# A change to a kernel

A Trainium2 kernel in Tile. Each change is traced through the code before it is run; then its result is given, and at the end why.

## The inputs

From the reference program:

~~~python
D_MODEL = 1024
BATCH = 1
SEQ = 1024
DEPTH = 1
EXPAND = 2
D_MIX = EXPAND * D_MODEL
RET_WIDTH = D_MIX // 2
MLA_WIDTH = D_MIX - RET_WIDTH
RET_V_DIM = 128
RET_QK_DIM = 64
RET_HEADS = RET_WIDTH // RET_V_DIM
MLA_V = 128
MLA_NOPE = 64
MLA_ROPE = 32
MLA_HEADS = MLA_WIDTH // MLA_V
Q_LORA = 384
KV_LORA = 256
CHUNK = 128
Q_BLOCK = 128
ROPE_BASE = 10000.0
EPS = 1e-6
SPLIT_SIZES = (
    RET_HEADS * RET_QK_DIM,
    RET_HEADS * RET_QK_DIM,
    RET_WIDTH,
    RET_WIDTH,
    Q_LORA,
    KV_LORA,
    MLA_ROPE,
    MLA_WIDTH,
)
D_IN = sum(SPLIT_SIZES)
kernel_name = "hybrid_retention_mla_block"
_drawn_inputs = setup_inputs
def setup_inputs(seed: int = 0) -> dict:
    key = jax.random.key(seed)
    ks = jax.random.split(key, 24)
    f32 = jnp.float32
    def nrm(k, shape, scale):
        return jax.random.normal(k, shape, f32) * scale
    def gain(k, shape):
        return 1.0 + 0.02 * jax.random.normal(k, shape, f32)
    x = jax.random.normal(ks[0], (BATCH, SEQ, D_MODEL), f32)
    c = jax.random.normal(ks[1], (BATCH, D_MODEL), f32)
    offsets = jax.random.randint(ks[2], (BATCH, 1), 0, 4096, dtype=jnp.int32)
    positions = jnp.arange(SEQ, dtype=jnp.int32)[None, :] + offsets
    heads = np.arange(RET_HEADS, dtype=np.float32)
    base_logit = jnp.asarray(np.log(2.0 ** (5.0 + heads) - 1.0), f32)
    return {
        "x": x,
        "c": c,
        "positions": positions,
        "norm_w": gain(ks[3], (D_MODEL,)),
        "w_ada": nrm(ks[4], (D_MODEL, 3 * D_MODEL), 0.2 * D_MODEL ** -0.5),
        "b_ada": nrm(ks[5], (3 * D_MODEL,), 0.02),
        "w_in": nrm(ks[6], (D_MODEL, D_IN), D_MODEL ** -0.5),
        "ret_decay_logit_fwd": base_logit + 0.1 * jax.random.normal(ks[7], (RET_HEADS,), f32),
        "ret_decay_logit_bwd": base_logit + 0.1 * jax.random.normal(ks[8], (RET_HEADS,), f32),
        "ret_gn_w": gain(ks[9], (RET_HEADS, RET_V_DIM)),
        "q_norm_w": gain(ks[10], (Q_LORA,)),
        "w_uq": nrm(ks[11], (Q_LORA, MLA_HEADS * (MLA_NOPE + MLA_ROPE)), Q_LORA ** -0.5),
        "kv_norm_w": gain(ks[12], (KV_LORA,)),
        "w_ukv": nrm(ks[13], (KV_LORA, MLA_HEADS * (MLA_NOPE + MLA_V)), KV_LORA ** -0.5),
        "qn_nope_w": gain(ks[14], (MLA_NOPE,)),
        "qn_rope_w": gain(ks[15], (MLA_ROPE,)),
        "kn_nope_w": gain(ks[16], (MLA_NOPE,)),
        "kn_rope_w": gain(ks[17], (MLA_ROPE,)),
        "mla_out_norm_w": gain(ks[18], (MLA_WIDTH,)),
        "w_out": nrm(ks[19], (D_MIX, D_MODEL), D_MIX ** -0.5),
    }
def setup_inputs(seed=0):
    import zlib
    import numpy as np
    out = dict(_drawn_inputs(seed))
    spreads = {}
    factors = {'norm_w': 8.0,
     'b_ada': 3.923,
     'ret_gn_w': 8.0,
     'q_norm_w': 8.0,
     'kv_norm_w': 8.0,
     'qn_nope_w': 8.0,
     'qn_rope_w': 8.0,
     'kn_nope_w': 8.0,
     'kn_rope_w': 8.0,
     'mla_out_norm_w': 8.0}
    for name, (base, spread) in spreads.items():
        noise = np.random.default_rng([zlib.crc32(name.encode()), seed]).standard_normal(out[name].shape)
        drawn = base * np.exp(spread * noise) if base else spread * noise
        out[name] = __import__('jax').numpy.asarray(drawn.astype(out[name].dtype))
    for name, factor in factors.items():
        out[name] = (out[name] * factor).astype(out[name].dtype)
    return out
~~~

## The kernel

This version passes the check below.

~~~python
from contextlib import ExitStack
import numpy as np
import concourse.bass as bass
import concourse.tile as tile
from concourse import mybir
from concourse.masks import make_identity
F32 = mybir.dt.float32
F32R = mybir.dt.float32r
I32 = mybir.dt.int32
AF = mybir.ActivationFunctionType
ALU = mybir.AluOpType
AX = mybir.AxisListType
PSUM = bass.MemoryType.PSUM
DRAM = bass.MemoryType.DRAM
P = 128
D = 1024
S = 1024
KT = D // P
NT = S // P
H = 8
QL = 384
KL = 256
EPS = 1e-6
MAGIC = 12582912.0
def body(tc, I, O):
    nc = tc.nc
    V, A, G, T, SY = nc.vector, nc.scalar, nc.gpsimd, nc.tensor, nc.sync
    top = ExitStack()
    const = top.enter_context(tc.tile_pool(name="const", bufs=1))
    dram = top.enter_context(tc.tile_pool(name="dram", bufs=1, space=DRAM))
    def ctile(name, cols, dt=F32):
        return const.tile([P, cols], dt, name=name, tag=name)
    sm_in = ctile("small", SMALL_N)
    SY.dma_start(out=sm_in, in_=I["small"])
    pos_i = ctile("pos", NT, I32)
    A.dma_start(out=pos_i, in_=I["pos"])
    (c_sb, nw, bada, lgt, gnw, qnw, kvnw, qk96, rw, monw, rowc, invf, rel) = (
        sm_in[:, o:o + n] for o, n in SMALL.values())
    rel = rel.rearrange("p (a b) -> p a b", a=3)
    ident = ctile("ident", P)
    make_identity(nc, ident)
    ones = ctile("ones", 1)
    V.memset(ones, 1.0)
    neghalf = ctile("neghalf", 24)
    V.memset(neghalf, -0.5)
    epst = ctile("epst", 24)
    V.memset(epst, EPS)
    def rstd(out, ms, n):
        e = const.tile([P, 24], F32, name="rs_e", tag="rs_e", bufs=3)
        G.tensor_tensor(out=e[:, :n], in0=ms, in1=epst[:, :n], op=ALU.add)
        G.tensor_tensor(out=out, in0=e[:, :n], in1=neghalf[:, :n], op=ALU.pow)
    def mm3(out, lh, ll, rh, rl, first, last, **kw):
        T.matmul(out, lh, rh, start=first, stop=False, **kw)
        T.matmul(out, lh, rl, start=False, stop=False, **kw)
        T.matmul(out, ll, rh, start=False, stop=last, **kw)
    p_lat = None
    s_h = ExitStack()
    s_ring = ExitStack()
    p_h = s_h.enter_context(tc.tile_pool(name="ph", bufs=1, side="left", reuse_waits="tile"))
    p_ring = s_ring.enter_context(tc.tile_pool(name="ring", bufs=7, side="right", reuse_waits="tile"))
    def split(raw, shape, tag_h="wh", tag_l="wl", pool=None):
        pool = pool or p_ring
        n = raw.shape[1]
        hi = pool.tile([P, n], F32R, name=tag_h, tag=tag_h)
        lo = pool.tile([P, n], F32R, name=tag_l, tag=tag_l)
        A.copy(out=hi, in_=raw)
        G.tensor_tensor(out=lo, in0=raw, in1=hi, op=ALU.subtract)
        return hi.rearrange(*shape[0], **shape[1]), lo.rearrange(*shape[0], **shape[1])
    def wpage(src, n, k, pool=None, tag="wr", bufs=2):
        raw = (pool or p_ring).tile([P, n], F32, name="wr", tag=tag, bufs=bufs)
        SY.dma_start(out=raw, in_=src)
        return split(raw, (("p (k n) -> p k n",), {"k": k}))
    ps1 = ExitStack()
    pp = ps1.enter_context(tc.tile_pool(name="ps1", bufs=1, space=PSUM, reuse_waits="tile"))
    def acc(n=512):
        return pp.tile([P, n], F32, name="acc", tag="acc", bufs=NACC)
    def sm(n=512):
        return pp.tile([P, n], F32, name="sm", tag="sm", bufs=8 - NACC)
    hh = [p_h.tile([P, S], F32R, name=f"hh{k}", tag=f"hh{k}") for k in range(KT)]
    hl = [p_h.tile([P, S], F32R, name=f"hl{k}", tag=f"hl{k}") for k in range(KT)]
    modg = ctile("modg", KT)
    s_w = [None] * KT
    ts_ = lambda t: slice(t * P, (t + 1) * P)
    rts = ExitStack()
    p_rc = rts.enter_context(tc.tile_pool(name="rc", bufs=1, side="left", reuse_waits="tile"))
    st = ExitStack()
    p_st = st.enter_context(tc.tile_pool(name="start", bufs=1, side="left", reuse_waits="tile"))
    sc_col = ctile("sc_col", KT)
    A.activation(sc_col, c_sb, AF.Silu)
    sc = p_ring.tile([P, D], F32, name="sc", tag="wr", bufs=2)
    def bcast_row(dst, r):
        for half in range(2):
            ps = sm()
            for q in range(4):
                t = half * 4 + q
                T.matmul(ps[:, ts_(q)], r[:, t:t + 1].broadcast_to([P, P]), ident, start=True, stop=True)
            A.copy(out=dst[:, half * 512:(half + 1) * 512], in_=ps)
    bcast_row(sc, sc_col)
    xn = p_st.tile([P, KT, S], F32, name="xn", tag="xn")
    r_x = ctile("r_x", NT)
    msq = ctile("msq", NT)
    def wa_tile(f, pool, tag, bufs):
        wa = pool.tile([P, D], F32, name="wa", tag=tag, bufs=bufs)
        SY.dma_start(out=wa, in_=I["w_ada"][f])
        return wa
    ld = {}
    def load(*what):
        for kind, n in what:
            if kind == "s" or kind == "b":
                ld[kind, n] = wa_tile(n + (KT if kind == "s" else 0), p_st, "xw", XW)
            else:
                t_ = p_st.tile([P, D], F32, name="x", tag="xw", bufs=XW)
                SY.dma_start(out=t_, in_=I["x"][ts_(n)] if kind == "x" else I["w_ret"][0][n])
                ld[kind, n] = t_
    def x_tile(t, bank):
        x_ = ld["x", t]
        A.activation(xn[:, :, ts_(t)], x_.rearrange("p (a b) -> p a b", b=P), AF.Square, accum_out=msq[:, t:t + 1])
        V.tensor_scalar(out=msq[:, t:t + 1], in0=msq[:, t:t + 1], scalar1=1.0 / D, scalar2=EPS, op0=ALU.mult, op1=ALU.add)
        G.tensor_tensor(out=r_x[:, t:t + 1], in0=msq[:, t:t + 1], in1=neghalf[:, 0:1], op=ALU.pow)
        V.tensor_scalar(out=x_, in0=x_, scalar1=r_x[:, t:t + 1], scalar2=None, op0=ALU.mult)
        for z in range(2):
            ps = bank()
            for q in range(4):
                T.transpose(ps[:, ts_(q)], x_[:, ts_(4 * z + q)], ident)
            dst, src = xn[:, 4 * z:4 * z + 4, ts_(t)], ps.rearrange("p (a b) -> p a b", a=4)
            if z == 0:
                A.copy(out=dst, in_=src)
            else:
                V.tensor_copy(out=dst, in_=src)
    b1s = {}
    def modulation(k):
        wa_s, wa_b = ld["s", k], ld["b", k]
        mp = p_st.tile([P, 2], F32, name="mp", tag="mp", bufs=3)
        V.scalar_tensor_tensor(out=wa_s, in0=wa_s, scalar=1.0, in1=sc, op0=ALU.mult, op1=ALU.mult,
                               accum_out=mp[:, 0:1])
        if k < KV0:
            V.scalar_tensor_tensor(out=wa_b, in0=wa_b, scalar=1.0, in1=sc, op0=ALU.mult, op1=ALU.mult,
                                   accum_out=mp[:, 1:2])
        else:
            G.tensor_tensor(out=wa_b, in0=wa_b, in1=sc, op=ALU.mult)
            A.activation(wa_b, wa_b, AF.Copy, accum_out=mp[:, 1:2])
        b1 = p_st.tile([P, 3], F32, name="b1", tag="b1", bufs=3)
        V.tensor_scalar(out=b1[:, 0:1], in0=mp[:, 0:1], scalar1=bada[:, KT + k:KT + k + 1], scalar2=1.0,
                        op0=ALU.add, op1=ALU.add)
        V.tensor_tensor(out=b1[:, 1:2], in0=b1[:, 0:1], in1=nw[:, k:k + 1], op=ALU.mult)
        V.tensor_tensor(out=b1[:, 2:3], in0=mp[:, 1:2], in1=bada[:, k:k + 1], op=ALU.add)
        b1s[k] = b1
    def features(k, half):
        sl = slice(half * 512, half * 512 + 512)
        V.tensor_scalar(out=xn[:, k, sl], in0=xn[:, k, sl], scalar1=b1s[k][:, 1:2], scalar2=b1s[k][:, 2:3],
                        op0=ALU.mult, op1=ALU.add)
        A.copy(out=hh[k][:, sl], in_=xn[:, k, sl])
        V.tensor_tensor(out=hl[k][:, sl], in0=xn[:, k, sl], in1=hh[k][:, sl], op=ALU.subtract)
    w0, acc0 = [], []
    def w_page(j):
        w0.append(split(ld["w", j], (("p (k n) -> p k n",), {"k": 2})))
    def products(k, lo, hi):
        wh, wl = w0[k // 2]
        for t in range(lo, hi):
            mm3(acc0[t], hh[k][:, ts_(t)], hl[k][:, ts_(t)], wh[:, k % 2], wl[:, k % 2], k == 0, k == KT - 1)
    load(*(("x", t) for t in range(4)), ("s", 0), ("b", 0), ("w", 0), ("x", 4))
    nxt = [("s", 1), ("b", 1), ("x", 5), ("x", 6)]
    for t in range(4):
        x_tile(t, acc)
        load(nxt[t])
    modulation(0)
    load(("x", 7), ("s", 2))
    w_page(0)
    load(("b", 2))
    acc0 += [acc() for _ in range(4)]
    features(0, 0)
    products(0, 0, 4)
    x_tile(4, sm)
    load(("w", 1))
    modulation(1)
    load(("s", 3), ("b", 3))
    features(1, 0)
    products(1, 0, 4)
    for t in range(5, NT):
        x_tile(t, sm)
        load((("s", 4), ("b", 4), ("w", 2))[t - 5])
    acc0 += [sm() for _ in range(NB0 - 4)]
    for k in range(2):
        features(k, 1)
        products(k, 4, NB0)
    for k in range(2, KT):
        modulation(k)
        if k < KT - 3:
            load(("s", k + 3), ("b", k + 3))
        if k % 2 == 0:
            w_page(k // 2)
            if k == 4:
                load(("w", 3))
        for half in range(2):
            features(k, half)
        products(k, 0, NB0)
    lg = ctile("lg", 16)
    lt = [ctile(f"lt{i}", 16) for i in range(5)]
    V.scalar_tensor_tensor(out=lt[0], in0=lgt, scalar=-1.0, in1=lgt, op0=ALU.mult, op1=ALU.max)
    A.activation(lt[1], lt[0], AF.Exp, scale=-1.0)
    V.tensor_scalar(out=lt[2], in0=lt[1], scalar1=2.0, scalar2=None, op0=ALU.add)
    V.reciprocal(out=lt[2], in_=lt[2])
    V.tensor_tensor(out=lt[1], in0=lt[1], in1=lt[2], op=ALU.mult)
    V.tensor_tensor(out=lt[2], in0=lt[1], in1=lt[1], op=ALU.mult)
    V.memset(lt[3], 1.0 / 17.0)
    for m in (15, 13, 11, 9, 7, 5, 3, 1):
        V.tensor_tensor(out=lt[3], in0=lt[3], in1=lt[2], op=ALU.mult)
        V.tensor_scalar(out=lt[3], in0=lt[3], scalar1=1.0 / m, scalar2=None, op0=ALU.add)
    V.tensor_tensor(out=lt[3], in0=lt[3], in1=lt[1], op=ALU.mult)
    V.tensor_scalar(out=lt[4], in0=lgt, scalar1=0.0, scalar2=None, op0=ALU.min)
    V.scalar_tensor_tensor(out=lg, in0=lt[3], scalar=-2.0, in1=lt[4], op0=ALU.mult, op1=ALU.add)
    lgs = ctile("lgs", H)
    V.tensor_copy(out=lgs[0:64], in_=lg[0:64, 0:8])
    V.tensor_copy(out=lgs[64:128], in_=lg[64:128, 8:16])
    gch = ctile("gch", H)
    A.activation(gch, lgs, AF.Exp, scale=128.0)
    kfac = const.tile([P, H, 2], F32, name="kfac", tag="kfac")
    A.activation(kfac[:, :, 0], lg[:, 0:8], AF.Exp, scale=rowc[:, 0:1])
    A.activation(kfac[:, :, 1], lg[:, 8:16], AF.Exp, scale=rowc[:, 1:2])
    V.tensor_scalar(out=kfac, in0=kfac, scalar1=0.125, scalar2=None, op0=ALU.mult)
    qfac = p_rc.tile([P, H, P], F32, name="qfac", tag="qfac")
    mask = p_rc.tile([P, H, P], F32, name="mask", tag="mask")
    for h in range(H):
        A.activation(qfac[:, h], rel[:, 2], AF.Exp, scale=lgs[:, h:h + 1])
        mt = p_st.tile([P, P], F32, name="mt", tag="mt", bufs=2)
        m2 = p_st.tile([P, P], F32, name="m2", tag="m2", bufs=1)
        G.tensor_scalar(out=mt, in0=rel[:, 1], scalar1=lg[:, 8 + h:9 + h], scalar2=0.0, op0=ALU.mult, op1=ALU.add)
        G.tensor_scalar(out=m2, in0=rel[:, 0], scalar1=lg[:, h:h + 1], scalar2=0.0, op0=ALU.mult, op1=ALU.add)
        G.tensor_tensor(out=mt, in0=mt, in1=m2, op=ALU.add)
        A.activation(mask[:, h], mt, AF.Exp)
    V.tensor_scalar(out=mask, in0=mask, scalar1=0.125, scalar2=None, op0=ALU.mult)
    Cr = const.tile([P, NT, 32], F32, name="Cr", tag="Cr")
    Sr = const.tile([P, NT, 32], F32, name="Sr", tag="Sr")
    posf = ctile("posf", NT)
    V.tensor_copy(out=posf, in_=pos_i)
    rtmp = p_st.tile([P, 4, NT, 32], F32, name="rtmp", tag="xw", bufs=XW)
    ang, nn, nh, yy = (rtmp[:, j] for j in range(4))
    for t in range(NT):
        V.tensor_scalar(out=ang[:, t], in0=invf, scalar1=posf[:, t:t + 1], scalar2=None, op0=ALU.mult)
    def rnd(out, in_, scale, magic):
        V.tensor_scalar(out=out, in0=in_, scalar1=scale, scalar2=magic, op0=ALU.mult, op1=ALU.add)
        V.tensor_scalar(out=out, in0=out, scalar1=-magic, scalar2=None, op0=ALU.add)
    def axpy(n, cst):
        V.scalar_tensor_tensor(out=yy, in0=n, scalar=-cst, in1=yy, op0=ALU.mult, op1=ALU.add)
    rnd(nn, ang, float(np.float32(1 / (2 * np.pi))), MAGIC)
    rnd(nh, nn, 1.0, MAGIC * 4096.0)
    V.tensor_tensor(out=nn, in0=nn, in1=nh, op=ALU.subtract)
    rest, parts = TWO_PI, []
    for bits in (9, 21, 33):
        cst = np.floor(rest * 2.0 ** bits) / 2.0 ** bits
        parts.append(float(cst))
        rest -= cst
    parts.append(float(np.float32(rest)))
    V.tensor_copy(out=yy, in_=ang)
    for cst in parts:
        axpy(nh, cst)
        axpy(nn, cst)
    rnd(nn, yy, float(np.float32(1 / (2 * np.pi))), MAGIC)
    two_hi = float(np.float32(TWO_PI))
    axpy(nn, two_hi)
    axpy(nn, TWO_PI - two_hi)
    V.tensor_scalar(out=yy, in0=yy, scalar1=PI_IN, scalar2=-PI_IN, op0=ALU.min, op1=ALU.max)
    A.activation(Sr, yy, AF.Sin)
    V.scalar_tensor_tensor(out=nn, in0=yy, scalar=-1.0, in1=yy, op0=ALU.mult, op1=ALU.max)
    V.tensor_scalar(out=nn, in0=nn, scalar1=-1.0, scalar2=HALF_PI, op0=ALU.mult, op1=ALU.add)
    A.activation(Cr, nn, AF.Sin)
    st.close()
    p_ret = rts.enter_context(tc.tile_pool(name="ret", bufs=1, side="left", reuse_waits="tile"))
    retD = dram.tile([H, P, S], F32, name="retD")
    mgD = dram.tile([H, P, S], F32, name="mgD")
    rbuf = [p_ret.tile([P, 8, 64], F32, name=f"rb{i}", tag=f"rb{i}") for i in range(2)]
    for b_ in rbuf:
        G.memset(b_, 0.0)
    for g in range(4):
        w = w0 if g == 0 else [wpage(I["w_ret"][g][j], 1024, 2) for j in range(4)]
        vv = []
        ST = p_ret.tile([P, NT, 2, P], F32, name="ST", tag="ST")
        sT = [None] * NT
        qdT = [None] * NT
        for t in range(NT):
            if g == 0 and t < NB0:
                ps = acc0[t]
            else:
                ps = acc()
                for k in range(KT):
                    wh, wl = w[k // 2]
                    mm3(ps, hh[k][:, ts_(t)], hl[k][:, ts_(t)], wh[:, k % 2], wl[:, k % 2], k == 0, k == KT - 1)
            v_ = p_ret.tile([P, 2, P], F32, name="v", tag="v", bufs=9)
            A.copy(out=v_.rearrange("p h d -> p (h d)"), in_=ps[:, 256:512])
            vv.append(v_)
            xq = ps[:, 0:256].rearrange("p (a d) -> p a d", d=32)
            t1 = p_ret.tile([P, 4, 2, 32], F32, name="t1", tag="t1", bufs=2)
            t2 = p_ret.tile([P, 4, 2, 32], F32, name="t2", tag="t2", bufs=2)
            V.tensor_tensor(out=t1.rearrange("p a b d -> p (a b) d"), in0=xq,
                            in1=Cr[:, t:t + 1].broadcast_to([P, 8, 32]), op=ALU.mult)
            V.tensor_tensor(out=t2.rearrange("p a b d -> p (a b) d"), in0=xq,
                            in1=Sr[:, t:t + 1].broadcast_to([P, 8, 32]), op=ALU.mult)
            r_ = rbuf[t % 2]
            rv = r_.rearrange("p (a z) d -> p a z d", z=2)[:, :, 0].rearrange("p a (b d) -> p a b d", b=2)
            G.tensor_tensor(out=rv[:, :, 0], in0=t1[:, :, 0], in1=t2[:, :, 1], op=ALU.subtract)
            G.tensor_tensor(out=rv[:, :, 1], in0=t1[:, :, 1], in1=t2[:, :, 0], op=ALU.add)
            V.tensor_copy(out=r_[:, 1:4:2], in_=r_[:, 0:4:2])
            kd = p_ret.tile([P, 2, 2, 64], F32, name="kd", tag="kd", bufs=2)
            for h in range(2):
                for d in range(2):
                    V.tensor_scalar(out=kd[:, h, d], in0=r_[:, 4 + 2 * h],
                                    scalar1=kfac[:, 2 * g + h, d:d + 1], scalar2=None, op0=ALU.mult)
            tp = sm(512)
            for a in range(4):
                T.transpose(tp[:, ts_(a)], r_[:, 2 * a:2 * a + 2].rearrange("p a b -> p (a b)"), ident)
            qkT_ = p_ret.tile([P, 4, P], F32, name="qkT", tag="qkT", bufs=2)
            A.copy(out=qkT_.rearrange("p a b -> p (a b)"), in_=tp)
            qdT_ = p_ret.tile([P, 2, P], F32, name="qdT", tag="qdT", bufs=8)
            V.tensor_tensor(out=qdT_, in0=tp[:, 0:256].rearrange("p (a b) -> p a b", a=2),
                            in1=qfac[:, 2 * g:2 * g + 2], op=ALU.mult)
            scp = sm(256)
            for h in range(2):
                T.matmul(scp[:, ts_(h)], qkT_[:, 2 + h], qkT_[:, h], start=True, stop=True)
            sT_ = p_ret.tile([P, 2, P], F32, name="sT", tag="sT", bufs=8)
            V.tensor_tensor(out=sT_, in0=scp.rearrange("p (h d) -> p h d", h=2), in1=mask[:, 2 * g:2 * g + 2],
                            op=ALU.mult)
            sT[t], qdT[t] = sT_, qdT_
            kv = sm(256)
            for h in range(2):
                T.matmul(kv[:, ts_(h)], kd[:, h].rearrange("p a b -> p (a b)"), v_[:, h], start=True, stop=True)
            kvv = kv.rearrange("p (h d) -> p h d", h=2)
            if t < NT - 1:
                if t == 0:
                    V.tensor_copy(out=ST[0:64, 1], in_=kvv[0:64])
                else:
                    for h in range(2):
                        V.scalar_tensor_tensor(out=ST[0:64, t + 1, h], in0=ST[0:64, t, h],
                                               scalar=gch[0:64, 2 * g + h:2 * g + h + 1], in1=kvv[0:64, h],
                                               op0=ALU.mult, op1=ALU.add)
            if t > 0:
                A.copy(out=ST[64:128, t - 1], in_=kvv[64:128])
        for t in range(NT - 2, 0, -1):
            for h in range(2):
                V.scalar_tensor_tensor(out=ST[64:128, t - 1, h], in0=ST[64:128, t, h],
                                       scalar=gch[64:128, 2 * g + h:2 * g + h + 1], in1=ST[64:128, t - 1, h],
                                       op0=ALU.mult, op1=ALU.add)
        wg = [wpage(I["w_rg"][g][j], 1024, 4) for j in range(2)]
        sg = p_ret.tile([P, 2, S], F32, name="sg", tag="sg")
        for h in range(2):
            for half in range(2):
                ps = acc()
                for k in range(KT):
                    wh, wl = wg[k // 4]
                    rh = hh[k][:, half * 512:half * 512 + 512]
                    rl = hl[k][:, half * 512:half * 512 + 512]
                    mm3(ps, wh[:, k % 4, ts_(h)], wl[:, k % 4, ts_(h)], rh, rl, k == 0, k == KT - 1)
                A.activation(sg[:, h, half * 512:half * 512 + 512], ps, AF.Silu)
        for half in range(2):
            mv = p_ret.tile([P, 4, 2, 2], F32, name="mv", tag="mv", bufs=2)
            ob = []
            for q in range(4):
                t = half * 4 + q
                op = sm(256)
                lo, hi = (64, 128) if t == 0 else (0, 64) if t == NT - 1 else (0, 128)
                for h in range(2):
                    T.matmul(op[:, ts_(h)], sT[t][:, h], vv[t][:, h], start=True, stop=False)
                    T.matmul(op[:, ts_(h)], qdT[t][lo:hi, h], ST[lo:hi, t, h], start=False, stop=True)
                o_ = p_ret.tile([P, 2, P], F32, name="o", tag="o", bufs=5)
                A.copy(out=o_.rearrange("p h d -> p (h d)"), in_=op)
                for h in range(2):
                    bs = p_ret.tile([P, 6], F32, name="bs", tag="bs", bufs=4)
                    V.bn_stats(out=bs, in_=o_[:, h])
                    V.bn_aggr(out=mv[:, q, h], in_=bs)
                ob.append(o_)
            rst = p_ret.tile([P, 4, 2], F32, name="rst", tag="rst", bufs=2)
            rstd(rst.rearrange("p a b -> p (a b)"), mv[:, :, :, 1].rearrange("p a b -> p (a b)"), 8)
            for q in range(4):
                for h in range(2):
                    V.tensor_scalar(out=ob[q][:, h], in0=ob[q][:, h], scalar1=mv[:, q, h, 0:1],
                                    scalar2=rst[:, q, h:h + 1], op0=ALU.subtract, op1=ALU.mult)
            for h in range(2):
                tp = sm()
                for q in range(4):
                    T.transpose(tp[:, ts_(q)], ob[q][:, h], ident)
                ro = p_ret.tile([P, 512], F32, name="ro", tag="ro", bufs=2)
                V.scalar_tensor_tensor(out=ro, in0=tp, scalar=gnw[:, 2 * g + h:2 * g + h + 1],
                                       in1=sg[:, h, half * 512:half * 512 + 512], op0=ALU.mult, op1=ALU.mult)
                SY.dma_start(out=retD[2 * g + h, :, half * 512:half * 512 + 512], in_=ro)
                if "dbg_ret" in O:
                    SY.dma_start(out=O["dbg_ret"][2 * g + h, :, half * 512:half * 512 + 512], in_=ro)
    def mla_gate(n, pool, tag):
        wg = [wpage(I["w_mg"][n][j], 1024, 4) for j in range(2)]
        for h in range(2):
            for half in range(2):
                ps = acc()
                sl = slice(half * 512, half * 512 + 512)
                for k in range(KT):
                    wh, wl = wg[k // 4]
                    mm3(ps, wh[:, k % 4, ts_(h)], wl[:, k % 4, ts_(h)], hh[k][:, sl], hl[k][:, sl],
                        k == 0, k == KT - 1)
                mo = pool.tile([P, 512], F32, name=tag, tag=tag, bufs=2)
                A.activation(mo, ps, AF.Silu)
                A.dma_start(out=mgD[2 * n + h, :, sl], in_=mo)
    for n in range(MG0):
        mla_gate(n, p_ret, "qkT")
    rts.close()
    s_ck, s_cq = ExitStack(), ExitStack()
    p_ck = s_ck.enter_context(tc.tile_pool(name="latk", bufs=1, side="right", reuse_waits="tile"))
    p_lat = s_cq.enter_context(tc.tile_pool(name="latq", bufs=1, side="right", reuse_waits="tile"))
    lw = ExitStack()
    p_lw = lw.enter_context(tc.tile_pool(name="latw", bufs=1, side="right", reuse_waits="tile"))
    cqh = [p_lat.tile([P, S], F32R, name=f"cqh{j}", tag=f"cqh{j}") for j in range(3)]
    cql = [p_lat.tile([P, S], F32R, name=f"cql{j}", tag=f"cql{j}") for j in range(3)]
    ckh = [p_ck.tile([P, S], F32R, name=f"ckh{j}", tag=f"ckh{j}") for j in range(2)]
    ckl = [p_ck.tile([P, S], F32R, name=f"ckl{j}", tag=f"ckl{j}") for j in range(2)]
    mtab = {}
    for i, (nm, tab) in enumerate((("Cq", Cr), ("Sq", Sr), ("Ck", Cr), ("Sk", Sr))):
        m = p_lat.tile([P, NT, 2, 16], F32, name=nm, tag=nm)
        w_ = rw[:, 32 * (i // 2):32 * (i // 2) + 32].rearrange("p (a d) -> p a d", a=2)
        V.tensor_tensor(out=m, in0=tab[:, :, 0:32:2].unsqueeze(2).broadcast_to([P, NT, 2, 16]),
                        in1=w_.unsqueeze(1).broadcast_to([P, NT, 2, 16]), op=ALU.mult)
        mtab[nm] = m
    krp = p_lat.tile([P, NT, 2, 16], F32, name="krp", tag="krp")
    def mla_rope(out, x, Ct, St, n, pool):
        t1 = pool.tile([P, n, 2, 16], F32, name=f"rp1_{n}", tag=f"rp1_{n}", bufs=2)
        t2 = pool.tile([P, n, 2, 16], F32, name=f"rp2_{n}", tag=f"rp2_{n}", bufs=2)
        V.tensor_tensor(out=t1, in0=x, in1=Ct.unsqueeze(1).broadcast_to([P, n, 2, 16]), op=ALU.mult)
        V.tensor_tensor(out=t2, in0=x, in1=St.unsqueeze(1).broadcast_to([P, n, 2, 16]), op=ALU.mult)
        G.tensor_tensor(out=out[:, :, 0], in0=t1[:, :, 0], in1=t2[:, :, 1], op=ALU.subtract)
        G.tensor_tensor(out=out[:, :, 1], in0=t1[:, :, 1], in1=t2[:, :, 0], op=ALU.add)
    def gate_column():
        sc2 = p_lw.tile([P, D], F32, name="sc2", tag="sc2")
        bcast_row(sc2, sc_col)
        for k in range(KT):
            wa = wa_tile(16 + k, p_lw, "wa", 1)
            V.scalar_tensor_tensor(out=wa, in0=wa, scalar=1.0, in1=sc2, op0=ALU.mult, op1=ALU.mult,
                                   accum_out=modg[:, k:k + 1])
        V.tensor_tensor(out=modg, in0=modg, in1=bada[:, 16:24], op=ALU.add)
    for unit in range(2):
        if unit == 1:
            gate_column()
        nm, parts_, his, los, wts = (("w_cq", ((0, 384),), cqh, cql, qnw),
                                     ("w_ckv", ((0, 256), (256, 288)), ckh, ckl, kvnw))[unit]
        n = parts_[-1][1]
        w = [wpage(I[nm][j], 2 * n, 2) for j in range(4)]
        for half in range(2):
            nrm = []
            for q in range(4):
                t = half * 4 + q
                ps = acc(n)
                for k in range(KT):
                    wh, wl = w[k // 2]
                    mm3(ps, hh[k][:, ts_(t)], hl[k][:, ts_(t)], wh[:, k % 2], wl[:, k % 2], k == 0, k == KT - 1)
                np_ = len(parts_)
                ss = p_lw.tile([P, 2], F32, name="ss", tag="ss", bufs=2)
                for i, (c0, c1) in enumerate(parts_):
                    jk = p_lw.tile([P, 384], F32, name="jk", tag="jk", bufs=1)
                    A.activation(jk[:, :c1 - c0], ps[:, c0:c1], AF.Square, accum_out=ss[:, i:i + 1])
                    V.tensor_scalar(out=ss[:, i:i + 1], in0=ss[:, i:i + 1], scalar1=1.0 / (c1 - c0), scalar2=EPS,
                                    op0=ALU.mult, op1=ALU.add)
                rr = p_lw.tile([P, 2], F32, name="rr", tag="rr", bufs=2)
                G.tensor_tensor(out=rr[:, :np_], in0=ss[:, :np_], in1=neghalf[:, :np_], op=ALU.pow)
                a_ = p_lw.tile([P, 384], F32, name="cn", tag="cn", bufs=6)
                for i, (c0, c1) in enumerate(parts_):
                    V.tensor_scalar(out=a_[:, c0:c1], in0=ps[:, c0:c1], scalar1=rr[:, i:i + 1], scalar2=None,
                                    op0=ALU.mult)
                if unit == 1:
                    mla_rope(krp[:, t:t + 1], a_[:, 256:288].rearrange("p (n a d) -> p n a d", n=1, a=2),
                             mtab["Ck"][:, t], mtab["Sk"][:, t], 1, p_lw)
                nrm.append(a_)
            for j in range(len(his)):
                tp = sm()
                for q in range(4):
                    T.transpose(tp[:, ts_(q)], nrm[q][:, ts_(j)], ident)
                sl = slice(half * 512, half * 512 + 512)
                A.activation(his[j][:, sl], tp, AF.Copy, scale=wts[:, j:j + 1])
                V.scalar_tensor_tensor(out=los[j][:, sl], in0=tp, scalar=wts[:, j:j + 1], in1=his[j][:, sl],
                                       op0=ALU.mult, op1=ALU.subtract)
    for n in range(MG0, 4):
        mla_gate(n, p_lat, "mo")
    lw.close()
    xyD = dram.tile([KT, P, S], F32, name="xyD")
    so = ExitStack()
    p_o = so.enter_context(tc.tile_pool(name="reto", bufs=1, side="right", reuse_waits="tile"))
    ohl = [[p_o.tile([P, S], F32R, name=f"o{n}{k}", tag=f"o{n}{k}") for n in "hl"] for k in range(2)]
    raws = [p_o.tile([P, S], F32, name="wro", tag="wro", bufs=2) for _ in range(2)]
    s_h.close()
    p_o2 = so.enter_context(tc.tile_pool(name="reto2", bufs=1, side="left", reuse_waits="tile"))
    ohl += [[p_o2.tile([P, S], F32R, name=f"o{n}{k}", tag=f"o{n}{k}") for n in "hl"] for k in range(2, KT)]
    oh, ol = zip(*ohl)
    for k in range(KT):
        raw = raws[k] if k < 2 else p_o.tile([P, S], F32, name="wro", tag="wro", bufs=2)
        SY.dma_start(out=raw, in_=retD[k])
        A.copy(out=oh[k], in_=raw)
        eng = V if k % 2 == 0 else G
        eng.tensor_tensor(out=ol[k], in0=raw, in1=oh[k], op=ALU.subtract)
    for f in range(KT):
        wh, wl = wpage(I["w_out"][f][0], 1024, KT)
        for z in range(2):
            sl = slice(z * 512, z * 512 + 512)
            ps = acc() if z == 0 else sm()
            for k in range(KT):
                mm3(ps, wh[:, k], wl[:, k], oh[k][:, sl], ol[k][:, sl], k == 0, k == KT - 1)
            xt = p_o2.tile([P, 512], F32, name="xt", tag="xt", bufs=4)
            SY.dma_start(out=xt, in_=I["xT"][f][:, sl])
            V.scalar_tensor_tensor(out=xt, in0=ps, scalar=modg[:, f:f + 1], in1=xt, op0=ALU.mult, op1=ALU.add)
            A.dma_start(out=xyD[f][:, sl], in_=xt)
    wuq = [wpage(I["w_uq"][j], 768, 1) for j in range(3)]
    wkv = [[None, None], [None, None]]
    for z in range(2):
        for j in range(2):
            wkv[j][z] = wpage(I["w_ukv"][j][z], 768, 1)
    so.close()
    s_v, s_qk, s_uw = ExitStack(), ExitStack(), ExitStack()
    p_v = s_v.enter_context(tc.tile_pool(name="pv", bufs=1, side="left", reuse_waits="tile"))
    p_qk = s_qk.enter_context(tc.tile_pool(name="pqk", bufs=1, side="left", reuse_waits="tile"))
    p_uw = s_uw.enter_context(tc.tile_pool(name="uw", bufs=1, side="left", reuse_waits="tile"))
    vall = p_v.tile([P, H, S], F32, name="vall", tag="vall")
    sqa = p_v.tile([P, S], F32, name="sqa", tag="sqa")
    q4 = [p_qk.tile([P, 4, H, 96], F32, name=f"q4{i}", tag=f"q4{i}") for i in range(2)]
    k4 = [p_qk.tile([P, 4, H, 96], F32, name=f"k4{i}", tag=f"k4{i}") for i in range(2)]
    qs = [q4[t // 4][:, t % 4] for t in range(NT)]
    ks = [k4[t // 4][:, t % 4] for t in range(NT)]
    for t in range(NT):
        ss = p_uw.tile([P, 24], F32, name="ss2", tag="ss2", bufs=2)
        for z in range(2):
            ps = acc(384)
            for j in range(3):
                wh, wl = wuq[j]
                c_ = slice(384 * z, 384 * z + 384)
                mm3(ps, cqh[j][:, ts_(t)], cql[j][:, ts_(t)], wh[:, 0, c_], wl[:, 0, c_], j == 0, j == 2)
            hs = slice(4 * z, 4 * z + 4)
            pv_ = ps.rearrange("p (h d) -> p h d", h=4)
            A.copy(out=qs[t][:, hs], in_=pv_)
            sq = p_ring.tile([P, 4, 96], F32, name="sq2", tag="wr", bufs=2)
            A.activation(sq, pv_, AF.Square, scale=0.125)
            V.tensor_reduce(out=ss[:, hs], in_=sq[:, :, 0:64], op=ALU.add, axis=AX.X)
            V.tensor_reduce(out=ss[:, 16 + 4 * z:20 + 4 * z], in_=sq[:, :, 64:96], op=ALU.add, axis=AX.X)
        ps = acc()
        for j in range(2):
            wh, wl = wkv[j][0]
            mm3(ps, ckh[j][:, ts_(t)], ckl[j][:, ts_(t)], wh[:, 0, 0:512], wl[:, 0, 0:512], j == 0, j == 1)
        pk = ps.rearrange("p (h d) -> p h d", h=8)
        A.copy(out=ks[t][:, :, 0:64], in_=pk)
        sq = p_ring.tile([P, H, 64], F32, name="sq3", tag="wr", bufs=2)
        A.activation(sq, pk, AF.Square, scale=0.125)
        V.tensor_reduce(out=ss[:, 8:16], in_=sq, op=ALU.add, axis=AX.X)
        V.tensor_scalar(out=ss[:, 0:16], in0=ss[:, 0:16], scalar1=EPS, scalar2=None, op0=ALU.add)
        V.tensor_scalar(out=ss[:, 16:24], in0=ss[:, 16:24], scalar1=2.0, scalar2=EPS, op0=ALU.mult, op1=ALU.add)
        rr = p_uw.tile([P, 24], F32, name="rr2", tag="rr2", bufs=2)
        G.tensor_tensor(out=rr, in0=ss, in1=neghalf, op=ALU.pow)
        if t == NT - 1:
            A.activation(ctile("warm", 1), rr[:, 0:1], AF.Exp, scale=0.0)
        for x_, r0, n in ((qs[t][:, :, 0:64], 0, 64), (qs[t][:, :, 64:96], 16, 32), (ks[t][:, :, 0:64], 8, 64)):
            V.tensor_tensor(out=x_, in0=x_, in1=rr[:, r0:r0 + 8].unsqueeze(2).broadcast_to([P, 8, n]), op=ALU.mult)
        qr = qs[t][:, :, 64:96].rearrange("p h (a d) -> p h a d", a=2)
        mla_rope(qr, qr, mtab["Cq"][:, t], mtab["Sq"][:, t], 8, p_uw)
        A.copy(out=ks[t][:, :, 64:96], in_=krp[:, t].rearrange("p a d -> p (a d)").unsqueeze(1).broadcast_to([P, 8, 32]))
    s_uw.close()
    s_cq.close()
    s_hd = ExitStack()
    p_hd = s_hd.enter_context(tc.tile_pool(name="hd", bufs=2, side="left", reuse_waits="tile"))
    sc_ = 96.0 ** -0.5
    def hd_pair(nm):
        return (p_hd.tile([P, S], F32R, name=nm + "h", tag=nm + "h"), p_hd.tile([P, S], F32R, name=nm + "l", tag=nm + "l"))
    def prep(h, bank):
        ops = {}
        def tr(nm, src, col, half):
            def go():
                if half == 0:
                    ops[nm] = hd_pair(nm)
                hi, lo = ops[nm]
                tp = bank()
                for q in range(4):
                    T.transpose(tp[0:96, ts_(q)], src[half * 4 + q][:, h], ident)
                sl = slice(half * 512, half * 512 + 512)
                A.activation(hi[0:96, sl], tp[0:96], AF.Copy, scale=qk96[0:96, col:col + 1])
                V.scalar_tensor_tensor(out=lo[0:96, sl], in0=tp[0:96], scalar=qk96[0:96, col:col + 1],
                                       in1=hi[0:96, sl], op0=ALU.mult, op1=ALU.subtract)
            return go
        def vsplit():
            vh = p_at.tile([P, S], F32R, name="vh", tag="vh", bufs=2)
            vl = p_at.tile([P, S], F32R, name="vl", tag="vl", bufs=2)
            A.copy(out=vh, in_=vall[:, h])
            G.tensor_tensor(out=vl, in0=vall[:, h], in1=vh, op=ALU.subtract)
            ops["v"] = (vh, vl)
        return ops, [tr("k", ks, 1, 0), tr("k", ks, 1, 1), tr("q", qs, 0, 0), tr("q", qs, 0, 1), vsplit]
    cur, todo = prep(0, sm)
    for p_ in todo[:4]:
        p_()
    for z, c0, n, h0 in ((0, 512, 256, 0), (1, 0, 512, 2), (1, 512, 256, 6)):
        for t in range(NT):
            ps = acc(n)
            for j in range(2):
                wh, wl = wkv[j][z]
                mm3(ps, ckh[j][:, ts_(t)], ckl[j][:, ts_(t)], wh[:, 0, c0:c0 + n], wl[:, 0, c0:c0 + n], j == 0, j == 1)
            A.copy(out=vall[:, h0:h0 + n // P, ts_(t)], in_=ps.rearrange("p (h d) -> p h d", d=P))
    s_ck.close()
    s_ring.close()
    ps1.close()
    at = ExitStack()
    p_at = at.enter_context(tc.tile_pool(name="att", bufs=1, side="right", reuse_waits="tile"))
    pps = at.enter_context(tc.tile_pool(name="ps2", bufs=2, space=PSUM, reuse_waits="tile"))
    todo[4]()
    def pt_bank():
        return pps.tile([P, 512], F32, name="pt", tag="pt", bufs=PT)
    def scores(ops, i):
        (qh, ql), (kh, kl) = ops["q"], ops["k"]
        sp = pps.tile([P, S], F32, name="sp", tag="sp")
        for half in range(2):
            sl = slice(half * 512, half * 512 + 512)
            mm3(sp[:, sl], qh[0:96, ts_(i)], ql[0:96, ts_(i)], kh[0:96, sl], kl[0:96, sl], True, True)
        st_ = p_at.tile([P, 4], F32, name="st", tag="st", bufs=4)
        V.tensor_reduce(out=st_[:, 0:1], in_=sp, op=ALU.max, axis=AX.X)
        V.tensor_scalar(out=st_[:, 1:2], in0=st_[:, 0:1], scalar1=-sc_, scalar2=None, op0=ALU.mult)
        pr = p_at.tile([P, S], F32, name="pr", tag="pr", bufs=2 + SKEW)
        A.activation(pr, sp, AF.Exp, bias=st_[:, 1:2], scale=sc_, accum_out=st_[:, 2:3])
        V.reciprocal(out=st_[:, 3:4], in_=st_[:, 2:3])
        G.tensor_scalar(out=pr, in0=pr, scalar1=st_[:, 3:4], scalar2=0.0, op0=ALU.mult, op1=ALU.add)
        return pr
    pbuf = {}
    def turn(pr, i):
        if i % 2 == 0:
            pbuf["h"] = [p_at.tile([P, 4, 256], F32R, name="ph", tag="ph", bufs=4) for _ in range(2)]
            pbuf["l"] = [p_at.tile([P, 4, 256], F32R, name="pl", tag="pl", bufs=4) for _ in range(2)]
        ph, pl = pbuf["h"], pbuf["l"]
        c_ = slice((i % 2) * P, (i % 2) * P + P)
        for half in range(2):
            tp = pt_bank()
            for q in range(4):
                T.transpose(tp[:, ts_(q)], pr[:, ts_(half * 4 + q)], ident)
            tv = tp.rearrange("p (a b) -> p a b", a=4)
            A.copy(out=ph[half][:, :, c_], in_=tv)
            V.tensor_tensor(out=pl[half][:, :, c_], in0=tv, in1=ph[half][:, :, c_], op=ALU.subtract)
    def values(ops, h, i):
        vh, vl = ops["v"]
        ph, pl = pbuf["h"], pbuf["l"]
        po = pps.tile([P, 256], F32, name="po", tag="po", bufs=PO)
        for j in range(NT):
            mm3(po, vh[:, ts_(j)], vl[:, ts_(j)], ph[j // 4][:, j % 4], pl[j // 4][:, j % 4], j == 0, j == NT - 1)
        sl = slice(256 * (i // 2), 256 * (i // 2) + 256)
        if h < H - 1:
            A.copy(out=vall[:, h, sl], in_=po)
            return
        sq = p_at.tile([P, 256], F32, name="sqh", tag="sqh", bufs=2)
        A.activation(sq, po, AF.Square)
        V.scalar_tensor_tensor(out=vall[:, h, sl], in0=po, scalar=monw[:, h:h + 1], in1=last["mg"][:, sl],
                               op0=ALU.mult, op1=ALU.mult)
        hi, lo = last["uh"]
        A.copy(out=hi[:, sl], in_=vall[:, h, sl])
        V.tensor_tensor(out=lo[:, sl], in0=vall[:, h, sl], in1=hi[:, sl], op=ALU.subtract)
        V.tensor_tensor(out=sqa[:, sl], in0=sqa[:, sl], in1=sq, op=ALU.add)
    def head_end(h):
        if h == 0:
            A.activation(sqa, vall[:, h], AF.Square)
        elif h < H - 1:
            sq = p_at.tile([P, S], F32, name="sqh", tag="sqh", bufs=2)
            G.tensor_tensor(out=sq, in0=vall[:, h], in1=vall[:, h], op=ALU.mult)
            G.tensor_tensor(out=sqa, in0=sqa, in1=sq, op=ALU.add)
        if h < H - 1:
            mg = p_at.tile([P, S], F32, name="mg", tag="mg", bufs=2)
            SY.dma_start(out=mg, in_=mgD[h])
            V.tensor_scalar(out=mg, in0=mg, scalar1=monw[:, h:h + 1], scalar2=None, op0=ALU.mult)
            G.tensor_tensor(out=vall[:, h], in0=vall[:, h], in1=mg, op=ALU.mult)
    uh, w3, last = {}, {}, {}
    def usplit(h, hi, lo, eng):
        def go():
            A.copy(out=hi, in_=vall[:, h])
            eng.tensor_tensor(out=lo, in0=vall[:, h], in1=hi, op=ALU.subtract)
            uh[h] = (hi, lo)
        return go
    def w3page(f):
        def go():
            raw = p_at.tile([P, D], F32, name="mg", tag="mg", bufs=2)
            SY.dma_start(out=raw, in_=I["w_out"][f][1])
            hi, lo = w3h[:, f % 3], w3l[:, f % 3]
            A.copy(out=hi, in_=raw)
            G.tensor_tensor(out=lo, in0=raw, in1=hi, op=ALU.subtract)
            w3[f] = (hi, lo)
        return go
    def last_begin():
        last["mg"] = p_at.tile([P, S], F32, name="mg", tag="mg", bufs=2)
        SY.dma_start(out=last["mg"], in_=mgD[H - 1])
    heads, queue = {0: cur}, []
    for n in range(H * NT + SKEW):
        h, i = divmod(n, NT)
        if n < H * NT:
            if i == 0 and h + 1 < H:
                heads[h + 1], todo = prep(h + 1, pt_bank)
            elif i == 0:
                u3h = p_qk.tile([P, 3, S], F32R, name="u3h", tag="q40")
                u3l = p_qk.tile([P, 3, S], F32R, name="u3l", tag="q41")
                w3h = p_qk.tile([P, 3, D], F32R, name="w3h", tag="k40")
                w3l = p_qk.tile([P, 3, D], F32R, name="w3l", tag="k41")
                todo = [w3page(0), usplit(0, *hd_pair("k"), G), usplit(1, *hd_pair("q"), V), w3page(1),
                        usplit(2, u3h[:, 0], u3l[:, 0], V), usplit(3, u3h[:, 1], u3l[:, 1], G)]
                last_begin()
                uh[H - 1] = last["uh"] = (u3h[:, 2], u3l[:, 2])
            pr = scores(heads[h], i)
        if n >= SKEW:
            lh, li, lp = queue.pop(0)
            turn(lp, li)
            if li % 2:
                values(heads[lh], lh, li)
            if li == NT - 1:
                head_end(lh)
        if n < H * NT:
            if 1 <= i <= len(todo):
                todo[i - 1]()
            queue.append((h, i, pr))
    usplit(4, p_at.tile([P, S], F32R, name="vh", tag="vh", bufs=2), p_at.tile([P, S], F32R, name="vl", tag="vl", bufs=2), V)()
    usplit(5, *hd_pair("k"), G)()
    usplit(6, *hd_pair("q"), V)()
    rb3 = sqa
    def branch_norm():
        ssq = pps.tile([P, 256], F32, name="po", tag="po", bufs=PO)
        for t in range(NT):
            T.matmul(ssq[:, t:t + 1], sqa[:, ts_(t)], ones, start=True, stop=True)
        ms3 = ctile("ms3", NT)
        V.tensor_scalar(out=ms3, in0=ssq[:, 0:NT], scalar1=1.0 / 1024, scalar2=EPS, op0=ALU.mult, op1=ALU.add)
        r3 = ctile("r3", NT)
        G.tensor_tensor(out=r3, in0=ms3, in1=neghalf[:, :NT], op=ALU.pow)
        for z in range(2):
            ps = pt_bank()
            for q in range(4):
                t = 4 * z + q
                T.matmul(ps[:, ts_(q)], r3[:, t:t + 1].broadcast_to([P, P]), ident, start=True, stop=True)
            A.copy(out=rb3[:, z * 512:z * 512 + 512], in_=ps)
    for f in range(KT):
        if f + 2 < KT:
            w3page(f + 2)()
        hi, lo = w3[f]
        if f == KT - 1:
            out = [pt_bank()[:, 0:256] for _ in range(3)] + [pps.tile([P, 256], F32, name="po", tag="po", bufs=PO)]
        elif f % 3 == 2:
            out = [pt_bank(), pt_bank()]
        else:
            ys = pps.tile([P, S], F32, name="sp", tag="sp")
            out = [ys[:, 0:512], ys[:, 512:1024]]
        n = S // len(out)
        cols = [slice(c, c + n) for c in range(0, S, n)]
        for y, sl in zip(out, cols):
            for k in range(H):
                uh_, ul_ = uh[k]
                mm3(y, hi[:, ts_(k)], lo[:, ts_(k)], uh_[:, sl], ul_[:, sl], k == 0, k == H - 1)
        if f == 0:
            branch_norm()
        for y, sl in zip(out, cols):
            xt = p_at.tile([P, n], F32, name="pl", tag="pl", bufs=4)
            SY.dma_start(out=xt, in_=xyD[f][:, sl])
            yt = p_at.tile([P, n], F32, name="pr", tag="pr", bufs=2 + SKEW)
            V.tensor_tensor(out=yt, in0=y, in1=rb3[:, sl], op=ALU.mult)
            V.scalar_tensor_tensor(out=xt, in0=yt, scalar=modg[:, f:f + 1], in1=xt, op0=ALU.mult, op1=ALU.add)
            SY.dma_start(out=O["out"][ts_(f), sl], in_=xt)
    at.close()
    s_hd.close()
    s_qk.close()
    s_v.close()
    top.close()
SMALL, SMALL_N = {}, 0
for _n, _w in (("c", KT), ("norm_w", KT), ("b_ada", 24), ("logits", 16), ("gn_w", H), ("q_norm_w", 3), ("kv_norm_w", 2),
               ("qk96", 2), ("rope_w", 64), ("mla_out_norm_w", H), ("rowc", 8), ("invf", 32), ("rel", 3 * P)):
    SMALL[_n] = (SMALL_N, _w)
    SMALL_N += _w
PT, PO, SKEW = 3, 1, 2
NB0, NACC, XW, KV0 = 6, 4, 8, 2
MG0 = 2
TWO_PI = 2 * np.pi
PI_IN = 3.1415925
HALF_PI = float(np.float32(np.pi / 2))
def layout(x, c, positions, norm_w, w_ada, b_ada, w_in, ret_decay_logit_fwd, ret_decay_logit_bwd, ret_gn_w,
           q_norm_w, w_uq, kv_norm_w, w_ukv, qn_nope_w, qn_rope_w, kn_nope_w, kn_rope_w, mla_out_norm_w, w_out):
    col = lambda a: np.ascontiguousarray(a.reshape(-1, P).T)
    i = np.arange(P, dtype=np.float32)
    a = {}
    a["x"] = x[0]
    a["xT"] = x[0].T.reshape(KT, P, S)
    a["c"] = col(c[0])
    a["pos"] = col(positions[0])
    a["norm_w"] = col(norm_w)
    a["b_ada"] = col(b_ada)
    a["w_ada"] = w_ada.T.reshape(24, P, D)
    a["logits"] = np.broadcast_to(np.concatenate([ret_decay_logit_fwd, ret_decay_logit_bwd]), (P, 16))
    a["gn_w"] = ret_gn_w.T
    a["q_norm_w"] = col(q_norm_w)
    a["kv_norm_w"] = col(kv_norm_w)
    one = np.ones(32, np.float32)
    a["qk96"] = np.stack([np.concatenate([qn_nope_w, one, one]), np.concatenate([kn_nope_w, one, one])], 1)
    a["rope_w"] = np.broadcast_to(np.concatenate([qn_rope_w, kn_rope_w]), (P, 64))
    a["mla_out_norm_w"] = col(mla_out_norm_w)
    rowc = np.zeros((P, 8), np.float32)
    rowc[:, 0] = 127 - i
    rowc[:, 1] = i
    rowc[:, 2:5] = 1.0 / QL, 1.0 / KL, 1.0 / 32
    a["rowc"] = rowc
    a["invf"] = np.broadcast_to((10000.0 ** (-np.arange(0, 64, 2) / 64.0)).astype(np.float32), (P, 32))
    rel = np.zeros((P, 3, P), np.float32)
    rel[:, 0] = np.maximum(i[None] - i[:, None], 0)
    rel[:, 1] = np.maximum(i[:, None] - i[None], 0)
    rel[:64, 2] = i + 1
    rel[64:, 2] = 128 - i
    a["rel"] = rel.reshape(P, 3 * P)
    a["small"] = np.concatenate([a.pop(n) for n in SMALL], 1)
    q, k, v, g = (w_in[:, s:e] for s, e in ((0, 512), (512, 1024), (1024, 2048), (2048, 3072)))
    cq, ckv, mg = w_in[:, 3072:3456], w_in[:, 3456:3744], w_in[:, 3744:]
    grp = [np.concatenate([q[:, 128 * n:128 * n + 128], k[:, 128 * n:128 * n + 128], v[:, 256 * n:256 * n + 256]], 1)
           for n in range(4)]
    page = lambda m, n: m.reshape(D // (n * P), n, P, -1).transpose(0, 2, 1, 3).reshape(D // (n * P), P, -1)
    a["w_ret"] = np.stack([page(m, 2) for m in grp])
    a["w_rg"] = np.stack([page(g[:, 256 * n:256 * n + 256], 4) for n in range(4)])
    a["w_mg"] = np.stack([page(mg[:, 256 * n:256 * n + 256], 4) for n in range(4)])
    a["w_cq"] = page(cq, 2)
    a["w_ckv"] = page(ckv, 2)
    a["w_uq"] = w_uq.reshape(3, P, 768)
    kv = w_ukv.reshape(KL, H, 192)
    kv = np.concatenate([kv[:, :, :64].reshape(KL, 512), kv[:, :, 64:].reshape(KL, 1024)], 1)
    a["w_ukv"] = kv.reshape(2, P, 2, 768).transpose(0, 2, 1, 3)
    a["w_out"] = w_out.reshape(2, KT, P, KT, P).transpose(3, 0, 2, 1, 4).reshape(KT, 2, P, D)
    return {n: np.ascontiguousarray(m) for n, m in a.items()}
def kernel(**inputs):
    import concourse.bacc as bacc
    from concourse.bass_utils import run_bass_kernel_spmd
    arrays = layout(**{n: np.asarray(a) for n, a in inputs.items()})
    nc = bacc.Bacc("TRN2", target_bir_lowering=False, num_devices=1)
    ins = {n: nc.dram_tensor(n, a.shape, mybir.dt.from_np(a.dtype), kind="ExternalInput").ap()
           for n, a in arrays.items()}
    outs = {"out": nc.dram_tensor("out", (D, S), F32, kind="ExternalOutput").ap()}
    with tile.TileContext(nc, schedule_with_timeline_sim=True) as tc:
        body(tc, ins, outs)
    r = run_bass_kernel_spmd(nc, [arrays], core_ids=[0])
    return np.ascontiguousarray(r.results[0]["out"].T)[None]
~~~

## The check

Each version is built for the chip and then run in the instruction-level simulator with its race detector on. The run must end, and the outputs must be finite and agree with the reference within bounds. A version can fail by a data race, a semaphore race, a deadlock, NaN or inf, wrong values, a read of memory that it has not written, or a refusal by the build. The simulator fills memory that was never written with NaN and refuses most reads of bytes that still belong to an earlier tile. Tile gives a tile its slot at its first write; tiles of one tag take their slots in the order in which the code first writes them, while other ready work may be reordered; a deadlock over slots is found when the kernel is built. The race detector takes semaphore waits and drains, with what follows from them, as order. Queue order serves between TensorE's matmuls and transposes, except in the row-tile case below; on another engine it does not order a compute instruction's write after an earlier compute instruction's read, whatever the distance. It also counts as data races, when nothing orders them, two engines on one PSUM bank and 32-partition quadrant, reads included; two matmuls from different row tiles of one tiling mode into one bank and quadrant; and two Pool instructions in which different Q7 cores both read or both write the same 16 partitions, the cores being counted from each operand's start partition. A wait on an engine's compute instruction covers its earlier compute instructions. Most reads of SBUF or PSUM bytes last written under another tensor's name are refused, padding included.

## Change 1, to the kernel above

~~~diff
--- before.py
+++ after.py
@@ -87,7 +87,7 @@
     p_st = st.enter_context(tc.tile_pool(name="start", bufs=1, side="left", reuse_waits="tile"))
     sc_col = ctile("sc_col", KT)
     A.activation(sc_col, c_sb, AF.Silu)
-    sc = p_ring.tile([P, D], F32, name="sc", tag="wr", bufs=2)
+    sc = p_ring.tile([P, D], F32, name="sc", tag="wh")
     def bcast_row(dst, r):
         for half in range(2):
             ps = sm()
@@ -106,12 +106,15 @@
     ld = {}
     def load(*what):
         for kind, n in what:
-            if kind == "s" or kind == "b":
-                ld[kind, n] = wa_tile(n + (KT if kind == "s" else 0), p_st, "xw", XW)
+            src = {"s": I["w_ada"][KT + n], "b": I["w_ada"][n], "x": I["x"][ts_(n)], "w": I["w_ret"][0][n % 4]}[kind]
+            if kind == "w":
+                t_ = p_ring.tile([P, D], F32, name="wr", tag="wr", bufs=2)
+            elif kind == "x" and n in WLX:
+                t_ = p_ring.tile([P, D], F32, name="xl", tag="wl")
             else:
                 t_ = p_st.tile([P, D], F32, name="x", tag="xw", bufs=XW)
-                SY.dma_start(out=t_, in_=I["x"][ts_(n)] if kind == "x" else I["w_ret"][0][n])
-                ld[kind, n] = t_
+            SY.dma_start(out=t_, in_=src)
+            ld[kind, n] = t_
     def x_tile(t, bank):
         x_ = ld["x", t]
         A.activation(xn[:, :, ts_(t)], x_.rearrange("p (a b) -> p a b", b=P), AF.Square, accum_out=msq[:, t:t + 1])
@@ -158,42 +161,46 @@
         wh, wl = w0[k // 2]
         for t in range(lo, hi):
             mm3(acc0[t], hh[k][:, ts_(t)], hl[k][:, ts_(t)], wh[:, k % 2], wl[:, k % 2], k == 0, k == KT - 1)
-    load(*(("x", t) for t in range(4)), ("s", 0), ("b", 0), ("w", 0), ("x", 4))
-    nxt = [("s", 1), ("b", 1), ("x", 5), ("x", 6)]
+    load(*(("x", t) for t in range(4)), ("s", 0), ("b", 0), ("w", 0), ("s", 1), ("b", 1), ("x", 4), ("x", 5))
+    nxt = (("s", 2), ("b", 2), ("x", 6), ("w", 1))
     for t in range(4):
         x_tile(t, acc)
         load(nxt[t])
     modulation(0)
-    load(("x", 7), ("s", 2))
+    load(("x", 7), ("s", 3))
     w_page(0)
-    load(("b", 2))
     acc0 += [acc() for _ in range(4)]
     features(0, 0)
     products(0, 0, 4)
-    x_tile(4, sm)
-    load(("w", 1))
     modulation(1)
-    load(("s", 3), ("b", 3))
+    load(("b", 3))
     features(1, 0)
     products(1, 0, 4)
-    for t in range(5, NT):
-        x_tile(t, sm)
-        load((("s", 4), ("b", 4), ("w", 2))[t - 5])
-    acc0 += [sm() for _ in range(NB0 - 4)]
-    for k in range(2):
+    x_tile(4, sm)
+    x_tile(5, sm)
+    load(("s", 4), ("b", 4))
+    modulation(2)
+    load(("s", 5), ("b", 5))
+    w_page(1)
+    load(("w", 2))
+    features(2, 0)
+    products(2, 0, 4)
+    x_tile(6, sm)
+    x_tile(7, sm)
+    load(("s", 6), ("b", 6))
+    acc0 += [sm() for _ in range(4)]
+    for k in range(3):
         features(k, 1)
-        products(k, 4, NB0)
-    for k in range(2, KT):
+        products(k, 4, 8)
+    for k in range(3, KT):
         modulation(k)
-        if k < KT - 3:
-            load(("s", k + 3), ("b", k + 3))
+        if k == 3:
+            load(("s", 7), ("b", 7), ("w", 3))
         if k % 2 == 0:
             w_page(k // 2)
-            if k == 4:
-                load(("w", 3))
         for half in range(2):
             features(k, half)
-        products(k, 0, NB0)
+        products(k, 0, 8)
     lg = ctile("lg", 16)
     lt = [ctile(f"lt{i}", 16) for i in range(5)]
     V.scalar_tensor_tensor(out=lt[0], in0=lgt, scalar=-1.0, in1=lgt, op0=ALU.mult, op1=ALU.max)
@@ -235,8 +242,8 @@
     V.tensor_copy(out=posf, in_=pos_i)
     rtmp = p_st.tile([P, 4, NT, 32], F32, name="rtmp", tag="xw", bufs=XW)
     ang, nn, nh, yy = (rtmp[:, j] for j in range(4))
-    for t in range(NT):
-        V.tensor_scalar(out=ang[:, t], in0=invf, scalar1=posf[:, t:t + 1], scalar2=None, op0=ALU.mult)
+    V.tensor_tensor(out=ang, in0=invf.unsqueeze(1).broadcast_to([P, NT, 32]),
+                    in1=posf.unsqueeze(2).broadcast_to([P, NT, 32]), op=ALU.mult)
     def rnd(out, in_, scale, magic):
         V.tensor_scalar(out=out, in0=in_, scalar1=scale, scalar2=magic, op0=ALU.mult, op1=ALU.add)
         V.tensor_scalar(out=out, in0=out, scalar1=-magic, scalar2=None, op0=ALU.add)
@@ -288,7 +295,11 @@
             v_ = p_ret.tile([P, 2, P], F32, name="v", tag="v", bufs=9)
             A.copy(out=v_.rearrange("p h d -> p (h d)"), in_=ps[:, 256:512])
             vv.append(v_)
-            xq = ps[:, 0:256].rearrange("p (a d) -> p a d", d=32)
+            xq = ps[:, 0:256]
+            if g == 0 and NACC <= t < NB0:
+                xq = p_ret.tile([P, 256], F32, name="xq", tag="o", bufs=5)
+                A.copy(out=xq, in_=ps[:, 0:256])
+            xq = xq.rearrange("p (a d) -> p a d", d=32)
             t1 = p_ret.tile([P, 4, 2, 32], F32, name="t1", tag="t1", bufs=2)
             t2 = p_ret.tile([P, 4, 2, 32], F32, name="t2", tag="t2", bufs=2)
             V.tensor_tensor(out=t1.rearrange("p a b d -> p (a b) d"), in0=xq,
@@ -758,7 +769,8 @@
     SMALL[_n] = (SMALL_N, _w)
     SMALL_N += _w
 PT, PO, SKEW = 3, 1, 2
-NB0, NACC, XW, KV0 = 6, 4, 8, 2
+NB0, NACC, XW, KV0 = 8, 4, 8, 2
+WLX = (4, 5, 6)
 MG0 = 2
 TWO_PI = 2 * np.pi
 PI_IN = 3.1415925
~~~

### Trace

1. Hunks in order.
   - `sc` moves from tag `wr` to tag `wh` in the ring pool (7 slots).
   - `load` sends `w` pages to ring tag `wr` (2 slots), x tiles 4, 5, 6 to ring tag `wl` (7 slots), and the rest to `xw` (8 slots).
   - The opening is reordered: modulation 2 and `products(2, 0, 4)` move ahead of x tiles 6 and 7, and `acc0` now holds four `acc` and four `sm` banks.
   - `ang` becomes one `V.tensor_tensor` with two broadcasts.
   - In the retention loop, `xq` for `NACC <= t < NB0` is copied into a `p_ret` tile of tag `o`.
   - Constants: `NB0` goes from 6 to 8, and `WLX` is new.

2. Ring tag `wh`. First writes run `sc`, four halves from `w_page(0..3)`, then two from `wg` of g=0: seven in total. The eighth, the first page of g=1, can take the slot of `sc`. Its last reader is the V/G multiply in `modulation(7)`, far earlier in the code. In the retention groups at most 4 `w` and 2 `wg` pages are live, six of seven. Each tile is 1024 fp32 = 4096 bytes, the tag's old size, so there is no growth.

3. Ring tag `wl`. Order is x4, x5, x6, lo0, lo1, lo2, lo3: seven. The eighth is the `lo` of `wg[0]`, which can take the slot of x4. That slot was last read by the transposes in `x_tile(4, sm)`. Each x tile is wholly written by `SY.dma_start(out=t_, in_=src)` before being read.

4. Ring tag `wr`, two slots: w0, w1, w2, w3. w2 is loaded after `w_page(0)` has read w0, and w3 after `w_page(1)` has read w1. `w_page(2)` at k=4 follows the load of w2, and `w_page(3)` at k=6 follows that of w3. `src` is built eagerly for every kind, with n from 0 to 7: `w_ada[KT + n]` reaches 15 of 24, `ts_(n)` stays within 1024 rows, and `n % 4` keeps the page index below 4.

5. Tag `xw`, eight slots, where a load on the SY queue could block the load that would free it. Order: x0 x1 x2 x3 s0 b0 s1 b1 fill all eight. Then, each paired with the eighth tile before it:
   - s2←x0, b2←x1, issued after x_tile(0) and x_tile(1).
   - x7←x2, s3←x3, after the loop.
   - b3←s0, s4←b0, freed by `modulation(0)`.
   - b4←s1, s5←b1, freed by `modulation(1)`.
   - b5←s2, s6←b2, freed by `modulation(2)`.
   - b6←x7, freed by `x_tile(7, sm)`.
   - s7←s3, b7←b3, freed by `modulation(3)`.
   - `rtmp`←s4.
   Every releasing reader precedes the load in code and needs only data loaded earlier. No cycle on the SY queue.

6. Tag `b1` has three slots. Are four live when `features(k, 1)` is delayed? b1s[0], [1], [2] are live through `for k in range(3)`, and b1s[3] is first written in `modulation(3)`, after it. Exactly three suffice. `mp` also has three, and each is consumed inside its own modulation.

7. Does late `x_tile` overwrite features already made? `x_tile(4..7)` writes `xn[:, :, ts_(t)]`, columns 512 to 1023 for every k. `features(0..2, 0)` rewrote columns 0 to 511 only, and `features(k, 1)` comes after x_tile(7). Disjoint, and each half is scaled once.

8. Accumulation. Banks 0..3 get k=0, 1, 2 from the three early calls and k=3..7 from the loop. Banks 4..7 get k=0, 1, 2 from `products(k, 4, 8)` and then 3..7. Start falls on k=0 and stop on k=7, each group alone in its bank. `w0[1]` exists before `products(2, 0, 4)` and serves k=3. One group per bank avoids the Trainium skill's PSUM page warning about a second `first_mm` clearing another group's bits.

9. PSUM supply. `sm` has `8 - NACC` = 4 slots. The x tiles use eight allocations, two per tile, each released by its copy to `xn`; `acc0[4..7]` then hold all four, and `acc0[0..3]` all of `acc`. At g=0, t=0, `tp = sm(512)` needs a slot that only the readers of `acc0[4..7]` can release, and these stand at t=4..7. Does this deadlock?
   - Readers of `acc0[4]` now are `A.copy(out=v_..., in_=ps[:, 256:512])` and `A.copy(out=xq, in_=ps[:, 0:256])`. V no longer reads that bank.
   - `v` has nine slots. The v copies of t=0..3 read finished `acc` banks and need no `sm`; v4 is fifth in its tag.
   - `xq` at t=4 is the first tile of tag `o`, and t=4..7 use four of its five slots. The later `o_` tiles stand behind them.
   - Both copies are therefore ready once `products(7, 0, 8)` and the `p_st` readers finish. None of the work in `p_st` asks for an `sm` slot after the banks are taken. Tile may place other ready work ahead of the stalled `qkT` copy, so ACT is not stuck behind it.
   - Slots then come free: `tp` t=0 takes that of `acc0[4]`, `scp` the next, `kv` the next. Those three are drained by ACT and V within one trip.
   Had V read banks 4..7 directly, `t1` with two slots would have chained back to `rbuf` and the t=0 transposes, which do need `tp`. The added copy cuts that chain.

10. After the copies, t=4: V reads `xq` `[P, 8, 32]` in SBUF, 256 columns all written by ACT under that name. The tile is 1024 bytes, the same as `[P, 2, P]` of `o`. For t<4 V still reads `acc` banks, with ACT's read of that bank held apart by the same-bank tracking. The five-slot `o` tag later needs four plus one, and `xq` tiles are freed by the `t1`/`t2` multiplies, which need no `o_`.

11. `p_ret` overlays `p_st`. Could an early v4 or xq write hit a live start tile? The allocations carry `reuse_waits="tile"`, so it waits for the readers of the start tiles on its own bytes; that delays the release of `sm` without closing a loop.

12. `ang`: output `rtmp[:, 0]` is `[P, 8, 32]`; `invf` `[P, 32]` is broadcast over t and `posf` `[P, 8]` over d. Element (t, d) is invf[d]·posf[t], one fp32 product as before. Both operands are SBUF tensors starting at partition 0, so the two-quadrant hang on the Trainium skill's VectorE page does not arise. `posf` is wholly written by the preceding `V.tensor_copy`.

13. Weighing. Tag counts, load order, feature halves and accumulation all close. The riskiest new access is the first write of `tp` at t=0 with all eight banks held. `A.copy(out=xq, in_=ps[:, 0:256])`, with nine `v` slots, closes it, provided the ready copies are scheduled ahead. The remaining doubt is a slot deadlock at build; the forecast is a pass.

Verdict before the run: it passes the check (chance of passing: 80 in 100).

### Result

The version passed the check.

## Why change 1 passed

A near version deadlocked:

~~~text
DeadlockException: Deadlock detected!
Tile sm_789 (needed by I-790, InstMatmult from kernel.py::317) is waiting for a slot of tag 'sm' (without tag= or offset=, a tile's tag is its name) of pool 'ps1' (bufs=4); all of that tag's slots are held by sm_382, sm_383, sm_384, sm_385.
Tile t1_911 (needed by I-913, InstTensorTensor from kernel.py::301) is waiting for a slot of tag 't1' (without tag= or offset=, a tile's tag is its name) of pool 'ret' (bufs=2); all of that tag's slots are held by t1_843, t1_877.
[cut]
~~~

From that version to this one:

~~~diff
--- before.py
+++ after.py
@@ -296,5 +296,9 @@
             A.copy(out=v_.rearrange("p h d -> p (h d)"), in_=ps[:, 256:512])
             vv.append(v_)
-            xq = ps[:, 0:256].rearrange("p (a d) -> p a d", d=32)
+            xq = ps[:, 0:256]
+            if g == 0 and NACC <= t < NB0:
+                xq = p_ret.tile([P, 256], F32, name="xq", tag="o", bufs=5)
+                A.copy(out=xq, in_=ps[:, 0:256])
+            xq = xq.rearrange("p (a d) -> p a d", d=32)
             t1 = p_ret.tile([P, 4, 2, 32], F32, name="t1", tag="t1", bufs=2)
             t2 = p_ret.tile([P, 4, 2, 32], F32, name="t2", tag="t2", bufs=2)
~~~

The risky place is the first retention group. With `NB0` at 8 and `NACC` at 4, `acc0[4..7]` hold all four `sm` slots, yet `tp = sm(512)` at t=0 needs one of them. Only the readers of t=4..7 release those banks.

In the near version V read them directly when writing `t1` and `t2`, and `t1` has two slots. The message shows `sm_789` waiting on four held slots, and `t1_911` waiting on `t1_843` and `t1_877`. From the instruction order, these are likely `tp` of t=0 and `t1` of t=4, with t=2 and t=3 holding the `t1` slots. The rotations of t=2 and t=3 write `rbuf[0]` and `rbuf[1]`, which the transposes of t=0 and t=1 must read first. Those transposes need `sm` slots, which closes the cycle.

`A.copy(out=xq, in_=ps[:, 0:256])` cuts it. Banks 4..7 are now read only by that copy and the `v_` copy. `v` has nine slots for eight tiles, and `xq` takes four of the five `o` slots ahead of every `o_`. Neither copy needs `sm`, `t1` or `rbuf`, so the banks are released. The deciding rule, that a slot goes to a tile only after its holder's readers, comes from the message and the stated slot order.

On a chip. No chip run of this version is shown, and a pass in the simulator leaves that open.

The trace in hindsight. The forecast was right. Step 9 decided it: it found all four `sm` slots held when `tp` is first needed, and traced the avoided chain through `t1`, `rbuf` and the t=0 transposes, as the near version's message bears out. The recount agrees on seven first writes each for `wh` and `wl`, eight `xw` slots and their successors down to `rtmp`, three live `b1` tiles, and four of five `o` slots. The pass settles the doubt left in steps 9 and 13, whether the ready copies would be scheduled ahead of the stalled work. No step rested on left-out lines.

To carry over. When accumulators computed ahead fill every slot of a PSUM tag that the consuming loop also allocates from, check that each of their readers can run without a tile, in any other tag, whose release depends on that loop's earlier trips.
